# A change to a kernel

A Trainium2 kernel in Tile. Each change is traced through the code before it is run; then its result is given, and at the end why.

## The inputs

From the reference program:

~~~python
D_MODEL = 1024
BATCH = 1
SEQ = 512
DEPTH = 2
GRID_W = 64
CTX_LEN = 256
N_HEADS = 8
HEAD_DIM = 64
V_DIM = 2 * HEAD_DIM
QK_W = N_HEADS * 2 * HEAD_DIM
ATTN_W = N_HEADS * V_DIM
Q_BLOCK = 128
ROPE_BASE = 10000.0
ROPE_AXIS_DIM = HEAD_DIM // 2
SSM_W = D_MODEL // 2
SSM_GROUP = 16
SSM_GROUPS = SSM_W // SSM_GROUP
SSM_STATE = 64
N_GROUPS = 4
EXPERTS_PER_GROUP = 8
N_EXPERTS = N_GROUPS * EXPERTS_PER_GROUP
TOP_K = 2
EXPERT_HIDDEN = D_MODEL // 2
MOE_BLOCK = 128
KVU_W = QK_W + ATTN_W + SSM_W
IN_W = KVU_W + QK_W + 2 * D_MODEL
ALPHA = (2.0 * DEPTH) ** 0.25
BETA = (8.0 * DEPTH) ** -0.25
LN_EPS = 1e-5
MOD_INIT = 0.5
kernel_name = 'hybrid_diffattn_s5_hmoe_prefix_trunk'
~~~

The reference program's inputs, by name, type and shape:

~~~text
x: float32 [1, 512, 1024]
c: float32 [1, 1024]
ctx: float32 [1, 256, 1024]
c_ctx: float32 [1024]
w_mod: float32 [2, 1024, 6144]
b_mod: float32 [2, 6144]
w_in: float32 [2, 1024, 5632]
lam_q1: float32 [2, 64]
lam_k1: float32 [2, 64]
lam_q2: float32 [2, 64]
lam_k2: float32 [2, 64]
subln_g: float32 [2, 128]
ssm_a_re: float32 [2, 2, 32, 64]
ssm_a_im: float32 [2, 2, 32, 64]
ssm_log_dt: float32 [2, 2, 32]
ssm_b_re: float32 [2, 2, 32, 64, 16]
ssm_b_im: float32 [2, 2, 32, 64, 16]
ssm_c_re: float32 [2, 2, 32, 16, 64]
ssm_c_im: float32 [2, 2, 32, 16, 64]
ssm_d: float32 [2, 512]
w_glu: float32 [2, 512, 512]
b_glu: float32 [2, 512]
w_pa: float32 [2, 1024, 1024]
w_ps: float32 [2, 512, 1024]
w_o: float32 [2, 1024, 1024]
ln1_g: float32 [2, 1024]
ln1_b: float32 [2, 1024]
router_g_w: float32 [2, 1024, 4]
router_g_b: float32 [2, 4]
router_e_w: float32 [2, 1024, 32]
router_e_b: float32 [2, 32]
moe_w1: float32 [2, 32, 1024, 512]
moe_w3: float32 [2, 32, 1024, 512]
moe_w2: float32 [2, 32, 512, 1024]
ln2_g: float32 [2, 1024]
ln2_b: float32 [2, 1024]
~~~

## The kernel

This version passes the check below. Parts that the changes do not touch are left out, as marked.

~~~python
import math
from contextlib import ExitStack
from itertools import chain
import numpy as np
import concourse.bass as bass
from concourse import mybir
F32 = mybir.dt.float32
F32R = mybir.dt.float32r
I32 = mybir.dt.int32
AF = mybir.ActivationFunctionType
ALU = mybir.AluOpType
AX = mybir.AxisListType
PSUM = bass.MemoryType.PSUM
DRAM = bass.MemoryType.DRAM
P = 128
D = 1024
LAT = 512
CTX = 256
TOK = LAT + CTX
DEPTH = 2
NH = 8
G = 32
NST = 64
GC = 16
STEP = 8
NBLK = TOK // STEP
NCTXB = CTX // STEP
NE = 32
FF = 512
LN_EPS = 1e-5
SMALL = 64
BIG = 128
MAXBIG = (23, 15)
NCH = tuple(NE + b for b in MAXBIG)
ALPHA = (2.0 * DEPTH) ** 0.25
GELU_C = math.sqrt(2.0 / math.pi)
TWO_PI_1 = 6.28125
TWO_PI_2 = 0.0019350051879882812
TWO_PI_3 = 2.0 * math.pi - 6.28125 - 0.0019350051879882812
ROUND = 12582912.0
CHAN = list(range(2, 10)) + [10 + 3 * j + i for j in range(4) for i in range(2)]
def _layout(inp):
    a = {}
    c = np.ascontiguousarray
# ... lines 45 to 51 stand in the diff
    wk, wv, wu, wq, wga, wgs = np.split(w, [1024, 2048, 2560, 3584, 4608], axis=2)
    def pairs(t):
        return t.reshape(DEPTH, D, 4, 4, 2, 2, 16).transpose(0, 1, 2, 5, 3, 4, 6).reshape(DEPTH, D, 4, 256)
    cols = [wu.reshape(DEPTH, D, 2, 256), wga.reshape(DEPTH, D, 4, 256), wgs.reshape(DEPTH, D, 4, 256)]
    kq = [pairs(wk), pairs(wq), wv.reshape(DEPTH, D, 4, 256)]
    cols.append(np.stack(kq, axis=3).reshape(DEPTH, D, 12, 256))
    w = np.concatenate(cols, axis=2)
    w = w.reshape(DEPTH, 8, P, 22, 256).transpose(0, 3, 2, 1, 4)
    a["w_in"] = c(w.reshape(DEPTH, 22, P, 2048))
    w = w[:, CHAN].reshape(DEPTH, len(CHAN), P, 8, 2, P).transpose(0, 1, 4, 2, 3, 5)
    a["w_in"][:, CHAN] = w.reshape(DEPTH, len(CHAN), 2, P, 1024).transpose(0, 1, 3, 2, 4).reshape(DEPTH, len(CHAN), P, 2048)
    a["lam"] = c(np.stack([inp["lam_q1"], inp["lam_k1"], inp["lam_q2"], inp["lam_k2"]], axis=1))
    a["subln"] = c(inp["subln_g"].reshape(DEPTH, P, 1))
    for n in ("a_re", "a_im"):
        a["s_" + n] = c(inp["ssm_" + n].transpose(0, 1, 3, 2).reshape(DEPTH, P, G))
    a["s_dt"] = c(inp["ssm_log_dt"])
    for n in ("b_re", "b_im"):
        a["s_" + n] = c(inp["ssm_" + n].transpose(0, 1, 3, 2, 4).reshape(DEPTH, P, G * GC))
    for n in ("c_re", "c_im"):
        a["s_" + n] = c(inp["ssm_" + n].transpose(0, 1, 4, 2, 3).reshape(DEPTH, P, G * GC))
    a["s_d"] = c(inp["ssm_d"].reshape(DEPTH, 8, 4, GC).transpose(0, 2, 3, 1))
    for n, kk in (("w_glu", 4), ("w_ps", 4), ("w_pa", 8)):
        nn = inp[n].shape[2] // P
        t = inp[n].reshape(DEPTH, kk, P, nn, P).transpose(0, 3, 2, 1, 4)
        if kk == 4:
            t = t.reshape(DEPTH, nn // 2, 2, P, 4, P).transpose(0, 1, 3, 2, 4, 5)
        a[n] = c(t.reshape(DEPTH, -1, P, 8 * P))
    a["w_o"] = c(inp["w_o"].reshape(DEPTH, 8, P, 4, 256).transpose(0, 3, 2, 1, 4).reshape(DEPTH, 4, P, 2048))
    a["b_glu"] = c(inp["b_glu"].reshape(DEPTH, 4, P).transpose(0, 2, 1))
    for n in ("ln1_g", "ln1_b", "ln2_g", "ln2_b"):
        a[n] = c(inp[n])
    rw = np.concatenate([inp["router_g_w"], inp["router_e_w"]], axis=2)
    a["rw"] = c(rw.reshape(DEPTH, 8, P, 36).transpose(0, 2, 1, 3).reshape(DEPTH, P, 8 * 36))
    a["rb"] = c(np.concatenate([inp["router_g_b"], inp["router_e_b"]], axis=1))
    for n in ("moe_w1", "moe_w3", "moe_w2"):
        a[n] = c(inp[n])
# ... lines 88 to 104 left out
    row = np.repeat(np.arange(rows, dtype=f32), 64)
    col = np.tile(np.arange(64, dtype=f32), rows)
    inv = f32(1.0) / (f32(10000.0) ** (np.arange(0, 32, 2, dtype=f32) / f32(32)))
    ang = np.concatenate([row[:, None] * inv, col[:, None] * inv], axis=-1).T
# ... lines 109 to 111 left out
def bc(ap, shape):
    return ap.to_broadcast(shape)
class Tags:
    def __init__(self, pool, bufs):
        self.p, self.bufs = pool, bufs
    def tile(self, shape, dtype, name, tag, bufs=None):
        return self.p.tile(shape, dtype, name=name, tag=tag, bufs=bufs or self.bufs[tag])
class Trunk:
    def __init__(self, ctx, tc, a):
# ... lines 121 to 123 left out
        self.cp = ctx.enter_context(tc.tile_pool(name="cp", reuse_waits="tile", bufs=1))
        self.dp = ctx.enter_context(tc.tile_pool(name="dp", reuse_waits="tile", bufs=1, space=DRAM))
# ... lines 126 to 130 left out
        self.ident, self.tri, self.sel2, self.eye16 = k[:, 0:128], k[:, 128:256], k[:, 256:258], k[:, 272:288]
# ... lines 132 to 137 left out
        self.d_mod = dp.tile([DEPTH, 2, 6 * D], F32, name="d_mod")
# ... lines 139 to 144 left out
        self.d_h = [dp.tile([n, D], F32, name=f"d_h{l}") for l, n in enumerate((TOK, LAT))]
        self.d_f = [dp.tile([2 * n, D], F32, name=f"d_f{l}") for l, n in enumerate((TOK, LAT))]
        self.nsplit = 0
    def pool(self, es, name, bufs=1, **kw):
        if "space" not in kw:
            kw["reuse_waits"] = "tile"
        return es.enter_context(self.tc.tile_pool(name=name, bufs=bufs, **kw))
    def fill(self, n=1):
        while n and self.fillers:
            try:
                next(self.fillers[0])
                n -= 1
            except StopIteration:
                self.fillers.pop(0)
    def split(self, hi, lo, src, eng=None):
        nc = self.nc
        nc.scalar.activation(hi, src, AF.Copy)
        (eng or nc.gpsimd).tensor_tensor(lo, src, hi.bitcast(F32), op=ALU.subtract)
    def exp(self, pool, x):
        v = self.nc.vector
        shp = [x.shape[0], x.shape[1]]
        n, r = (pool.tile(shp, F32, name=t, tag=t) for t in ("exp_n", "exp_r"))
        ni = pool.tile(shp, I32, name="exp_i", tag="exp_i")
        v.tensor_scalar(x, x, 88.0, -110.0, ALU.min, ALU.max)
        v.tensor_scalar(n, x, 1.0 / math.log(2.0), ROUND, ALU.mult, ALU.add)
        v.tensor_scalar(n, n, ROUND, -127.0, ALU.subtract, ALU.max)
        v.scalar_tensor_tensor(r, n, -0.693359375, x, ALU.mult, ALU.add)
        v.scalar_tensor_tensor(r, n, 2.12194440054690583e-4, r, ALU.mult, ALU.add)
        v.tensor_scalar(n, n, 127.0, 8388608.0, ALU.add, ALU.mult)
        v.tensor_copy(ni, n)
        v.tensor_scalar(x, r, 1.0 / 5040, None, ALU.mult)
        for k in (720, 120, 24, 6, 2, 1):
            v.scalar_tensor_tensor(x, x, 1.0 / k, r, ALU.add, ALU.mult)
        v.scalar_tensor_tensor(x, x, 1.0, ni.bitcast(F32), ALU.add, ALU.mult)
    def mod_init(self, l0_only=False):
        nc, cp, a = self.nc, self.cp, self.a
        cr = cp.tile([P, 2, 8], F32, name="cr")
        nc.sync.dma_start(cr, a["c"].rearrange("v (p k) -> p v k", k=8))
        th = cp.tile([P, 2, 8], F32, name="cth")
        nc.scalar.activation(th, cr, AF.Tanh, scale=0.5)
        nc.vector.tensor_scalar(th, th, 0.5, 0.5, ALU.mult, ALU.add)
        self.cv = cp.tile([P, 8, 32], F32, name="cv")
        nc.vector.memset(self.cv, 0.0)
        nc.vector.tensor_tensor(self.cv[:, :, 0:2].rearrange("p k v -> p v k"), cr, th, op=ALU.mult)
        self.modc, self.bmc = [], []
        for l in range(DEPTH):
            self.modc.append(cp.tile([P, 16, 2], F32, name=f"modc{l}"))
            b = cp.tile([P, 16], F32, name=f"bmc{l}")
# ... lines 193 to 252 stand in the diff
            yield
    def make_hx(self, l):
        nc, a, pp = self.nc, self.a, self.pp
        self.hh = self.hp.tile([P, 8, TOK], F32R, name="hh")
        self.hl = self.hp.tile([P, 8, TOK], F32R, name="hl")
        xs = []
        for t in range(6):
            x = self.xp.tile([P, D], F32, name=f"x{t}", tag=f"x{t}")
            if l == 0:
                src = a["ctx"][t * P:(t + 1) * P] if t < 2 else a["x"][(t - 2) * P:(t - 1) * P]
            else:
                src = self.d_x[1][t * P:(t + 1) * P]
            nc.sync.dma_start(x, src)
            xs.append(x)
        for k in range(8):
            h = self.xp.tile([P, TOK], F32, name="h32", tag="h32", bufs=2)
            pc = pp.tile([P, 512], F32, name="tc", tag="pj")
            for t in range(2):
                nc.tensor.transpose(pc[:, t * P:(t + 1) * P], xs[t][:, k * P:(k + 1) * P], self.ident)
            pl = pp.tile([P, 512], F32, name="tl", tag="pj")
            for t in range(4):
                nc.tensor.transpose(pl[:, t * P:(t + 1) * P], xs[2 + t][:, k * P:(k + 1) * P], self.ident)
            m = self.modc[l]
            nc.vector.tensor_scalar(h[:, 0:CTX], pc[:, 0:CTX], m[:, 8 + k, 1:2], m[:, k, 1:2], ALU.mult, ALU.add)
            nc.vector.tensor_scalar(h[:, CTX:TOK], pl, m[:, 8 + k, 0:1], m[:, k, 0:1], ALU.mult, ALU.add)
            self.split(self.hh[:, k], self.hl[:, k], h, nc.vector if k % 2 else nc.gpsimd)
    def w_chunk(self, src, pool=None, tag="w{}"):
        nc = self.nc
        hi, lo = [], []
        n = 256
        for h in range(src.shape[1] // 1024):
            raw = self.wr.tile([P, 4, 256], F32, name="raw", tag="raw")
            nc.sync.dma_start(raw.rearrange("p k c -> p (k c)"), src[:, h * 1024:(h + 1) * 1024])
            wh = (pool or self.wp).tile([P, 4, 256], F32R, name="wh", tag=tag.format("h", h))
            wl = (pool or self.wp).tile([P, 4, 256], F32R, name="wl", tag=tag.format("l", h))
            self.split(wh, wl, raw)
            hi += [wh[:, k] for k in range(4)]
            lo += [wl[:, k] for k in range(4)]
        return hi, lo
# ... lines 292 to 294 left out
        nc.tensor.matmul(ps, ah, bh, start=first, stop=False)
        nc.tensor.matmul(ps, ah, bl, start=False, stop=False)
        nc.tensor.matmul(ps, al, bh, start=False, stop=last)
    def proj_t(self, ps, w, lo, hi):
        for k in range(8):
            self.mm3(ps, (w[0][k], w[1][k]), (self.hh[:, k, lo:hi], self.hl[:, k, lo:hi]), k == 0, k == 7)
# ... lines 301 to 304 left out
    def ssm_params(self, l):
# ... lines 306 to 310 left out
        are, aim, dt = t32("are"), t32("aim"), t32("dt")
        nc.scalar.dma_start(are, a["s_a_re"][l])
        nc.scalar.dma_start(aim, a["s_a_im"][l])
        for d in range(2):
            nc.scalar.dma_start(dt[64 * d:64 * d + 64], a["s_dt"][l, d:d + 1].to_broadcast([64, G]))
# ... lines 316 to 322 left out
        v.tensor_tensor(er, are, dt, op=ALU.mult)
# ... lines 324 to 345 left out
        v.tensor_tensor(t1, are, are, op=ALU.mult)
# ... lines 347 to 351 left out
        v.tensor_tensor(t1, am, are, op=ALU.mult)
# ... lines 353 to 367 left out
        for h in (1, 2, 4):
            yr, yi = (bc(t[:, h:h + 1], [P, h, G]) for t in (pr, pi))
# ... lines 370 to 377 left out
        for i, t in enumerate((pr, pi)):
# ... lines 379 to 384 left out
            self.p9.append(p9)
            self.pw.append(pw)
# ... lines 387 to 390 left out
        frb, fib = bc(fr[:, :, None], [P, G, GC]), bc(fi[:, :, None], [P, G, GC])
# ... lines 392 to 395 left out
    def ssm_in(self, ch, eng):
        nc, pp, st = self.nc, self.pp, self.st
# ... lines 398 to 401 left out
        x = [bc(self.bb[i][:, g0:g0 + 4, None, :], shp) for i in range(2)]
        y = [bc(self.pw[i][:, :, g0:g0 + 4].rearrange("p s g -> p g s")[:, :, :, None], shp) for i in range(2)]
        self.cmul(W[0], W[1], x[0], x[1], y[0], y[1], tmp, eng)
        B = []
        for i in range(2):
# ... lines 407 to 411 left out
            B.append(b)
        return B
    def ssm_v(self, ch, B):
        nc, pp = self.nc, self.pp
# ... lines 416 to 437 left out
    def ssm_kern(self, ch, eng):
        nc, pp, st = self.nc, self.pp, self.st
# ... lines 440 to 443 left out
        x = [bc(self.cm[i][:, g0:g0 + 4, None, :], shp) for i in range(2)]
        y = [bc(self.p9[i][:, :, g0:g0 + 4].rearrange("p s g -> p g s")[:, :, :, None], shp) for i in range(2)]
# ... lines 446 to 455 left out
        ps = pp.tile([P, 512], F32, name="Lps", tag="s")
# ... lines 457 to 470 left out
        nc, pp, st = self.nc, self.pp, self.st
# ... lines 472 to 480 left out
        ps = pp.tile([P, 512], F32, name="Yps", tag="s")
# ... lines 482 to 497 left out
        nc, pp = self.nc, self.pp
# ... lines 499 to 508 left out
        ps = self.pp.tile([P, 512], F32, name="Ups", tag="s")
        uj = st.tile([NBLK, 8, 64], F32, name="uj", tag="uj", bufs=2)
        nc.sync.dma_start(uj, self.d_u.rearrange("(j s) n -> j s n", s=8)[:, :, 64 * ch:64 * ch + 64])
        ug = st.tile([NBLK, 4, 8, GC], F32, name="ug", tag="ug", bufs=2)
        nc.gpsimd.tensor_copy(ug.rearrange("p g s c -> p s g c"), uj.rearrange("p s (g c) -> p s g c", c=GC))
        for g in range(4):
            nc.tensor.transpose(ps[:, g * NBLK:(g + 1) * NBLK], ug[:, g].rearrange("p s c -> p (s c)"), self.ident[0:NBLK, 0:NBLK])
        nc.vector.tensor_copy(self.U[:, 4 * ch:4 * ch + 4].rearrange("p g j -> p (g j)"), ps[:, 0:4 * NBLK])
    def mixers(self, l, own):
        nc, a, tc, pool = self.nc, self.a, self.tc, self.pool
        lo = self.segs(l)[0][0]
        with ExitStack() as es:
            self.pp = Tags(pool(es, "pp1", space=PSUM), {"pj": 3, "s": 3, "T": 1, "O": 1})
            self.mtags = "T", "O"
            self.gp = pool(es, "gp")
            with ExitStack() as e1:
                self.sp = pool(e1, "ssm_p")
                with ExitStack() as et:
                    self.spt = pool(et, "ssm_pt", side="right")
                    self.ssm_params(l)
                self.sd = self.sp.tile([P, 8], F32, name="sd")
                nc.vector.memset(self.sd, 0.0)
                for j in range(4):
                    nc.scalar.dma_start(self.sd[32 * j:32 * j + GC], a["s_d"][l, j])
                eu = pool(e1, "ssm_u")
                with ExitStack() as e2:
                    self.st = pool(e2, "ssm_t", side="right")
                    engs = [nc.gpsimd if ch in (2, 5, 7) else nc.vector for ch in range(8)]
                    B = [self.ssm_in(ch, engs[ch]) for ch in range(3)]
                    with ExitStack() as ex:
# ... lines 539 to 553 stand in the diff
                    self.fill(1)
                    for ch in range(8):
                        self.u_turn(ch)
                        self.ssm_v(ch, B[ch])
                        self.fill(ch % 2)
                self.st = st = pool(e1, "ssm_o", side="right")
                self.gbufs = 3
                self.E = [st.tile([P, 4, 15, GC], F32, name=f"E{i}") for i in range(2)]
                for t in self.E:
                    nc.gpsimd.memset(t, 0.0)
                K = [self.ssm_kern(ch, nc.gpsimd) for ch in range(2)]
                self.ssm_scan(nc.vector)
                K.append(self.ssm_kern(2, nc.gpsimd))
                self.fill(7)
                for ct in range(4):
                    Yj = st.tile([NBLK, 8, P], F32, name="Yj", tag="Yj")
                    for h in range(2):
                        ch = 2 * ct + h
                        if ch + 3 < 8:
                            K.append(self.ssm_kern(ch + 3, nc.gpsimd if ch == 2 else nc.vector))
                        self.ssm_out(ch, *K[ch], Yj[:, :, 64 * h:64 * h + 64])
                        self.fill(1)
                    y = st.tile([P, NBLK, 8], F32, name="y", tag="y")
                    for sh in range(2):
                        ps = self.pp.tile([P, 512], F32, name="ytp", tag="s")
                        for s in range(4):
                            nc.tensor.transpose(ps[:, s * NBLK:(s + 1) * NBLK], Yj[:, 4 * sh + s], self.ident[0:NBLK, 0:NBLK])
                        nc.scalar.copy(y[:, :, 4 * sh:4 * sh + 4].rearrange("p j s -> p s j"), ps[:, 0:4 * NBLK].rearrange("p (s j) -> p s j", s=4))
                    y = y.rearrange("p j s -> p (j s)")[:, lo:]
                    t = st.tile([P, TOK], F32, name="yt", tag="yt")
                    self.gelu(y, t[:, lo:])
                    nc.sync.dma_start(self.d_y[ct][:, lo:], y)
# ... lines 586 to 594 stand in the diff
    def gates(self, l):
        nc, a = self.nc, self.a
        lo = self.segs(l)[0][0]
        for q, n4 in ((q, n4) for q in (1, 0) for n4 in range(4)):
            for n in range(2):
                w = self.w_pair(a["w_in"][l, 2 + 4 * q + n4][:, n * 1024:(n + 1) * 1024])
                g = self.gp.tile([P, TOK], F32, name="gt", tag="gt", bufs=1)
                for s0, s1 in self.segs(l):
                    ps = self.pp.tile([P, 512], F32, name="gps", tag="pj")
                    self.proj_t(ps[:, 0:s1 - s0], w, s0, s1)
                    nc.scalar.activation(g[:, s0:s1], ps[:, 0:s1 - s0], AF.Tanh, scale=0.5)
                nc.gpsimd.tensor_scalar(g[:, lo:], g[:, lo:], 0.5, 0.5, ALU.mult, ALU.add)
                nc.sync.dma_start(self.d_gate[q, 2 * n4 + n][:, lo:], g[:, lo:])
                yield
    def lam(self, l, lam_init):
        nc, ap = self.nc, self.ap
        r = ap.tile([P, 4, 64], F32, name="lamr")
        nc.scalar.dma_start(r.rearrange("p i d -> p (i d)"), self.a["lam"][l].rearrange("i d -> (i d)")[None, :].to_broadcast([P, 256]))
        e = ap.tile([P, 2], F32, name="lame")
        pr = ap.tile([P, 2, 64], F32, name="lamp")
        rr = r.rearrange("p (i t) d -> p i t d", t=2)
        nc.vector.tensor_tensor(pr, rr[:, :, 0], rr[:, :, 1], op=ALU.mult)
        nc.vector.tensor_reduce(e, pr, axis=AX.X, op=ALU.add)
        self.exp(ap, e)
        self.lamc = ap.tile([P, 1], F32, name="lamc")
        nc.vector.tensor_tensor(self.lamc, e[:, 0:1], e[:, 1:2], op=ALU.subtract)
        nc.vector.tensor_scalar(self.lamc, self.lamc, lam_init, None, ALU.add)
    def w_load(self):
        if self.wsrc:
            raw = self.wr.tile([P, 1024], F32, name="raw", tag="raw")
            self.nc.sync.dma_start(raw, self.wsrc.pop(0))
            self.wraw.append(raw)
    def w_split(self):
        if self.wraw:
            wh = self.wp.tile([P, 1024], F32R, name="wh", tag="wh")
            wl = self.wp.tile([P, 1024], F32R, name="wl", tag="wl")
            self.split(wh, wl, self.wraw.pop(0))
            self.wready.append((wh, wl))
            self.w_load()
    def w_views(self, n):
        wh, wl = self.wready.pop(0)
        return [[t[:, i * n:(i + 1) * n] for i in range(1024 // n)] for t in (wh, wl)]
# ... lines 637 to 640 left out
    def group(self, l, j):
        nc, pp, bp = self.nc, self.pp, self.bp
        cos, sin = self.rope[:, 0], self.rope[:, 1]
        self.parts[j] = {}
        for which in "kq":
            sc = 0.125 if which == "q" else 1.0
            lo = CTX if which == "q" and l == DEPTH - 1 else 0
            hi = [bp.tile([P, TOK], F32R, name=f"fh{n}", tag=f"fh{n}", bufs=2) for n in range(2)]
            lw = [bp.tile([P, TOK], F32R, name=f"fl{n}", tag=f"fl{n}", bufs=2) for n in range(2)]
            f, t = ([bp.tile([P, LAT], F32, name=f"{m}{n}", tag=f"{m}{n}") for n in range(2)] for m in ("f", "rt"))
            for n in range(2):
                w = self.w_views(P)
                p_ = pp.tile([P, 512], F32, name="qkps", tag="pj")
                for k in range(8):
                    self.mm3(p_, (w[0][k], w[1][k]), (self.hh[:, k, CTX:], self.hl[:, k, CTX:]), k == 0, k == 7)
                    if k == 3:
                        yield
# ... lines 658 to 661 left out
                yield
                nc.vector.scalar_tensor_tensor(f[n], p_, sc, cos, ALU.mult, ALU.mult)
                nc.vector.scalar_tensor_tensor(t[1 - n], p_, sc, sin, ALU.mult, ALU.mult)
                if lo == 0:
                    p_ = pp.tile([P, 512], F32, name="qkpc", tag="pj")[:, 0:CTX]
                    self.proj_t(p_, w, 0, CTX)
                    yield
                    nc.scalar.activation(hi[n][:, 0:CTX], p_, AF.Copy, scale=sc)
                    nc.vector.scalar_tensor_tensor(lw[n][:, 0:CTX], p_, sc, hi[n][:, 0:CTX].bitcast(F32), ALU.mult, ALU.subtract)
            for n in range(2):
                nc.gpsimd.tensor_tensor(f[n], f[n], t[n], op=ALU.subtract if n == 0 else ALU.add)
            self.later += [lambda n=n, hi=hi, lw=lw, f=f: self.split(hi[n][:, CTX:], lw[n][:, CTX:], f[n], nc.vector if n else nc.gpsimd) for n in range(2)]
            self.parts[j][which] = hi, lw
        w = [a + b for a, b in zip(self.w_views(256), self.w_views(256))]
        v = [[bp.tile([P, 6, P], F32R, name=n, tag=n, bufs=3) for n in ("vh", "vl")] for h in range(2)]
        self.parts[j]["v"] = v
        for t in range(6):
# ... lines 679 to 682 left out
            yield
# ... lines 684 to 686 left out
    def stack(self, l, h):
        nc, bp = self.nc, self.bp
        (kh, kl), (qh, ql) = (self.parts[h // 2][n] for n in "kq")
        lo = CTX if l == DEPTH - 1 else 0
        out = []
        for name, src, lo in (("KH", kh + kh, 0), ("KL", kl + kl, 0), ("Q", qh + ql, lo)):
            t = bp.tile([P, 2, TOK], F32R, name=name, tag=name, bufs=2)
# ... lines 694 to 697 left out
            out.append(t)
        self.heads[h] = out
    def attention(self, l, lam_init, eh, ea):
        nc, a = self.nc, self.a
        with ExitStack() as es:
            pp = self.pp = Tags(self.pool(es, "pp2", space=PSUM), {"pj": 2, "S": 2, "T": 1, "O": 1})
            self.mtags = "pj", "pj"
            bp = self.bp = self.ap = self.pool(es, "bp")
            self.rope = bp.tile([P, 2, LAT], F32, name="rope")
            nc.sync.dma_start(self.rope, a["rope"])
            self.lam(l, lam_init)
            sub = bp.tile([P, 1], F32, name="sub")
            nc.scalar.dma_start(sub, a["subln"][l])
            nc.vector.tensor_scalar(sub, sub, 1.0 - lam_init, None, ALU.mult)
            es.enter_context(self.tc.manual_schedule())
            self.heads, self.parts = {}, {}
            self.wsrc = [a["w_in"][l, 10 + 3 * j + c][:, n * 1024:(n + 1) * 1024] for j in range(4) for c in (0, 1, 2) for n in range(2)]
            self.wraw, self.wready, self.later = [], [], []
            self.w_load()
            self.w_load()
            self.w_split()
            for _ in self.group(l, 0):
                pass
            self.tick()
            self.stack(l, 0)
            self.stack(l, 1)
            units = []
            for h in range(NH):
                for t0, nk in ((CTX, 6), (CTX + 256, 6)) + (((0, 2),) if l < DEPTH - 1 else ()):
# ... lines 727 to 733 stand in the diff
                if i == 0:
                    for _ in more or ():
                        pass
                    if j == 3:
                        eh.close()
                        at = self.pool(ea, "at", side="right")
                        self.ath, self.atl = (at.tile([P, 8, TOK], F32R, name=n) for n in ("ath", "atl"))
                    more = self.group(l, j + 1) if j < 3 else self.heads_back(l) if j == 3 else iter(())
                half, nq = per // 2, 12 if l == 0 else 10
                if j >= 3:
                    steps = 2
                elif i < half:
                    steps = (i + 1) * nq // half - i * nq // half
                else:
                    k = i - half
                    steps = 5 * k // (half - 1) - 5 * (k - 1) // (half - 1) if k else 0
                cur = self.scores(p, s) if p else None
                if done:
                    self.values(done)
                if last:
                    self.norm2(last, sub)
                if steps > 0:
                    next(more, None)
                if cur:
# ... lines 758 to 769 stand in the diff
                if p and s == 1 and p is units[(p["h"] + 1) * per // 2 - 1][0] and p["h"] + 2 < NH:
                    while "q" not in self.parts[p["h"] // 2 + 1]:
# ... lines 772 to 779 stand in the diff
        q0, nkey = p["t0"] + s * P, p["nk"] * P
        cur = {"pair": p, "s": s, "p": [], "z": [], "S": []}
        for m in range(2):
            S = self.pp.tile([P, 1024], F32, name="S", tag="S")
            for c0 in range(0, nkey, 512):
                c1 = min(c0 + 512, nkey)
                nc.tensor.matmul(S[:, c0:c1], Q[:, m, q0:q0 + P], KH[:, m, c0:c1], start=True, stop=False)
                nc.tensor.matmul(S[:, c0:c1], Q[:, m, q0:q0 + P], KL[:, m, c0:c1], start=False, stop=True)
            nm = bp.tile([P, 1], F32, name="nm", tag="nm", bufs=4)
            nc.vector.tensor_reduce(nm, S[:, 0:nkey], axis=AX.X, op=ALU.max, negate=True)
            e = bp.tile([P, TOK], F32, name=f"p{m}", tag=f"p{m}", bufs=2 - m)
            z = bp.tile([P, 1], F32, name="z", tag="z", bufs=4)
            nc.scalar.activation(e[:, 0:nkey], S[:, 0:nkey], AF.Exp, bias=nm, accum_out=z)
            cur["p"].append(e[:, 0:nkey])
            cur["z"].append(z)
            cur["S"].append(S)
        return cur
    def soften(self, cur):
        nc, bp = self.nc, self.bp
        (p0, p1), r = cur["p"], []
        for m in range(2):
            r.append(bp.tile([P, 1], F32, name="rz", tag="rz", bufs=4))
            nc.vector.reciprocal(r[m], cur["z"][m])
        nc.vector.tensor_tensor(r[1], r[1], self.lamc, op=ALU.mult)
        nc.vector.tensor_scalar(p1, p1, r[1], None, ALU.mult)
        nc.vector.scalar_tensor_tensor(p0, p0, r[0], p1, ALU.mult, ALU.subtract)
    def turn(self, u, cur):
        nc, bp, p, s = self.nc, self.bp, u["pair"], u["s"]
        if s == 0:
            p["ah"] = bp.tile([P, 6, 256], F32R, name="ah", tag="ah")
            p["al"] = bp.tile([P, 6, 256], F32R, name="al", tag="al")
        for k0 in range(0, p["nk"], 4):
# ... lines 812 to 814 left out
            else:
                T = u["S"][1][:, 768:1024] if cur is None else cur["S"][1][:, 768:1024]
# ... lines 817 to 820 left out
    def values(self, p):
        nc, bp = self.nc, self.bp
# ... lines 823 to 826 left out
        p["o"] = bp.tile([P, 256], F32, name="o", tag="o")
        p["sq"] = bp.tile([P, 256], F32, name="sq", tag="sq")
        nc.scalar.copy(p["o"], O[:, 0:256])
        nc.scalar.activation(p["sq"], O[:, 0:256], AF.Square)
    def norm1(self, p):
# ... lines 832 to 834 left out
        r = self.bp.tile([P, 2], F32, name="hr", tag="hr", bufs=2)
        nc.vector.tensor_scalar(r, O[:, 256:258], 1.0 / P, LN_EPS, ALU.mult, ALU.add)
        nc.gpsimd.tensor_tensor(r, r, bc(self.mhalf, [P, 2]), op=ALU.pow)
# ... lines 838 to 847 left out
    def heads_back(self, l):
        lo = self.segs(l)[0][0]
        for h in range(6):
            o = self.bp.tile([P, TOK], F32, name="oh", tag="fh0", bufs=2)
            self.nc.sync.dma_start(o[:, lo:], self.d_o[h][:, lo:])
            yield
# ... lines 854 to 856 left out
    def row(self, pool, name, src, tag=None):
        t = pool.tile([P, D], F32, name=name, tag=tag or name)
        self.nc.sync.dma_start(t, src.to_broadcast([P, D]))
        return t
    def modrow(self, pool, l, v, sec, name, tag=None):
        return self.row(pool, name, self.d_mod[l][v:v + 1, sec * D:(sec + 1) * D], tag)
    def w_pair(self, src):
        nc = self.nc
        raw = self.wr.tile([P, 8, P], F32, name="raw", tag="raw")
        nc.sync.dma_start(raw.rearrange("p k c -> p (k c)"), src)
        wh = self.wp.tile([P, 8, P], F32R, name="wh", tag="wh")
        wl = self.wp.tile([P, 8, P], F32R, name="wl", tag="wl")
        self.split(wh, wl, raw)
        return [wh[:, k] for k in range(8)], [wl[:, k] for k in range(8)]
    def glu(self, l):
        nc, pp, a = self.nc, self.pp, self.a
        with ExitStack() as es:
# ... lines 874 to 880 left out
            for ct in range(4):
# ... lines 882 to 884 left out
                gs.append(y)
# ... lines 886 to 898 left out
            for n in range(8):
                if n % 2 == 0:
                    w = self.w_pair(a["w_ps"][l, n // 2])
                    self.fill(1)
# ... lines 903 to 912 left out
        nc, pp, a = self.nc, self.pp, self.a
        lo = self.segs(l)[0][0]
# ... lines 915 to 942 left out
    def out_proj(self, l, g1, w):
        nc, pp, a, op = self.nc, self.pp, self.a, self.op
        tiles = list(range(6) if l == 0 else range(2, 6))
# ... lines 946 to 959 left out
        nc.sync.dma_start(rb, a["rb"][l:l + 1].to_broadcast([P, 36]))
        lng = self.row(op, "lng", a["ln1_g"][l:l + 1])
        lnb = self.row(op, "lnb", a["ln1_b"][l:l + 1])
# ... lines 963 to 1004 left out
            for t in tiles[0:2]:
                chunk(c, t)
        for i, t in enumerate(tiles):
            if i >= 2:
                load(t)
            for c in range(0 if i >= 2 else 2, 4):
                chunk(c, t)
            if i:
                finish(tiles[i - 1])
        finish(tiles[-1])
        self.lgs = lgs
    def merge(self, l, ea):
        with ExitStack() as es:
            self.pp = Tags(self.pool(es, "pp3", space=PSUM), {"pj": 4, "T": 2, "O": 2})
            wo = self.pool(es, "wo")
            mm = self.pool(es, "mm")
            self.mh = mm.tile([P, 8, TOK], F32R, name="mh")
            self.ml = mm.tile([P, 8, TOK], F32R, name="ml")
            self.branches(l)
            w = [self.w_chunk(self.a["w_o"][l, c], wo, f"wo{c}" + "{}{}") for c in range(2)]
            g1 = {v: self.modrow(wo, l, v, 2, f"g1{v}") for v in ((1, 0) if l == 0 else (0,))}
            ea.close()
            self.op = self.pool(es, "op", side="right")
            self.out_proj(l, g1, w)
    def dense(self, l, lam_init, alone=False):
        own = l == 0 or alone
        with ExitStack() as es, ExitStack() as ea, ExitStack() as eh:
            self.wr = self.pool(es, "wr", 2)
            self.wp = self.pool(es, "wp", 3)
# ... lines 1034 to 1041 stand in the diff
        nc, pp, rp, rt = self.nc, self.pp, self.rp, self.rt
        v = nc.vector
        nt = 6 if l == 0 else 4
        lg = self.lgs[:, 6 - nt:6]
        el = lg[:, :, 4:36].rearrange("p t (g e) -> p t g e", e=8)
        def tl(shape, name, pool=None, dt=F32):
            return (pool or rt).tile([P] + list(shape), dt, name=name)
        def first_max(vals, n, name, pool=None):
            m = tl([nt], name + "m", pool)
            v.tensor_reduce(m, vals, axis=AX.X, op=ALU.max)
            c = tl([nt, n], name + "c")
            v.tensor_tensor(c, vals, bc(m[:, :, None], [P, nt, n]), op=ALU.is_equal)
            v.scalar_tensor_tensor(c, c, -1000.0, bc(self.iota[:, None, 0:n], [P, nt, n]), ALU.mult, ALU.add)
            mi = tl([nt], name + "i")
            v.tensor_reduce(mi, c, axis=AX.X, op=ALU.min)
            v.tensor_tensor(c, c, bc(mi[:, :, None], [P, nt, n]), op=ALU.is_equal)
            return m, c
        gm, G_ = first_max(lg[:, :, 0:4], 4, "rg")
        t4 = tl([nt, 4, 8], "t4")
        v.tensor_tensor(t4, el, bc(G_[:, :, :, None], [P, nt, 4, 8]), op=ALU.mult)
        es = tl([nt, 8], "es")
        v.tensor_reduce(es, t4.rearrange("p t g e -> p t e g"), axis=AX.X, op=ALU.add)
        m1, O1 = first_max(es, 8, "r1")
        es2 = tl([nt, 8], "es2")
        v.scalar_tensor_tensor(es2, O1, -3.0e38, es, ALU.mult, ALU.add)
        m2, O2 = first_max(es2, 8, "r2")
        E = []
        for i, O in enumerate((O1, O2)):
            e = tl([nt, 4, 8], f"E{i}")
            v.tensor_tensor(e, bc(G_[:, :, :, None], [P, nt, 4, 8]), bc(O[:, :, None, :], [P, nt, 4, 8]), op=ALU.mult)
            E.append(e.rearrange("p t g e -> p t (g e)"))
# ... lines 1073 to 1093 left out
        for i in range(2):
            v.tensor_tensor_scan(inc[:, i], bc(self.ones[:, 0:1], [P, NE]), R[:, 2 * i], 0.0, ALU.mult, ALU.add)
# ... lines 1096 to 1103 left out
        v.tensor_tensor(pb, pos[:, 0:n_].rearrange("p (t e) -> p t e", e=NE), bc(base[:, None, :], [P, nt, NE]), op=ALU.add)
# ... lines 1105 to 1108 left out
        hi, lo, tid = tl([2, nt], "hi"), tl([2, nt], "lo"), tl([nt], "tid")
        v.tensor_scalar(hi, sl, 0.5, 1.0 / P, ALU.add, ALU.mult)
        v.tensor_scalar(hi, hi, 0.5, ROUND, ALU.subtract, ALU.add)
        v.tensor_scalar(hi, hi, ROUND, None, ALU.subtract)
        v.scalar_tensor_tensor(lo, hi, -float(P), sl, ALU.mult, ALU.add)
# ... lines 1114 to 1116 left out
        for i in range(2):
            for t in range(nt):
# ... lines 1119 to 1121 left out
                v.tensor_scalar(oh[:, 0], self.iota[:, 0:nch], hi[:, i, t:t + 1], tid[:, t:t + 1], ALU.is_equal, ALU.mult)
                v.tensor_scalar(oh[:, 1], self.iota[:, 0:nch], hi[:, i, t:t + 1], -float((2 - i) * nt * P), ALU.is_equal, ALU.mult)
# ... lines 1124 to 1159 left out
        v.tensor_tensor(ge.rearrange("p (t g) -> p t g", g=4), lg[:, :, 0:4], bc(gm[:, :, None], [P, nt, 4]), op=ALU.subtract)
# ... lines 1161 to 1170 left out
    def experts(self, l):
        nc, tc, pp, a = self.nc, self.tc, self.pp, self.a
# ... lines 1173 to 1176 left out
        S = SMALL
        def load(i, hi, engines=None):
            kw = {} if engines is None else {"engines": engines}
            return nc.values_load(self.regs[0:1, i:i + 1], min_val=0, max_val=hi, skip_runtime_bounds_check_because=why, **kw)
        ns, nb, nm, npair = load(o, NE), load(o + 1, nbig), load(o + 2, NE), load(o + 3, nbig)
        wk = self.wk
        AH, AL, W = ({n: [self.Ap.tile([P, 2048], dt, name=f"{t}{n}_{h}") for h in range(2)] for n in "132"}
# ... lines 1184 to 1186 left out
        xT = wk.tile([P, 8, S], F32, name="xT")
# ... lines 1188 to 1207 left out
        def xsmall(i):
            r = slice(S * (i % 2), S * (i % 2) + S)
# ... lines 1210 to 1216 left out
        def turn_small(i):
            if i < NE:
                x, ident = xsmall(i)
                xp = pp.tile([P, 512], F32, name="xp", tag="x")
                for k in range(8):
                    nc.tensor.transpose(xp[:, k * S:(k + 1) * S], x[:, k * P:(k + 1) * P], ident)
# ... lines 1223 to 1231 left out
        class Small:
            def __init__(me, i):
                me.i = i
            def h(me):
                hp = []
                for n in range(2):
                    h = pp.tile([P, 512], F32, name="hs", tag=f"hs{n}")
                    for k in range(8):
                        for j in range(2):
                            f0 = (k % 4) * 512 + j * 256
                            nc.tensor.matmul(h[S * j:S * j + S, 0:256], xT[:, k], W["13"[n]][k // 4][:, f0:f0 + 256], start=k == 0, stop=k == 7)
                    hp.append(h[:, 0:256])
# ... lines 1244 to 1251 left out
            def gt(me):
# ... lines 1253 to 1255 left out
                me.gT = wk.tile([P, 4, S], F32, name="gT", tag="gT", bufs=1)
                nc.vector.tensor_copy(me.gT.rearrange("p k s -> p (k s)"), gp[:, 0:4 * S])
            def y(me):
                yp = pp.tile([P, 1024], F32, name="yp", tag="y")
                for kt in range(4):
                    for j in range(2):
                        f0 = (kt % 2) * D + j * 512
                        nc.tensor.matmul(yp[S * j:S * j + S, 0:512], me.gT[:, (kt % 2) * 2 + kt // 2], W["2"][kt // 2][:, f0:f0 + 512], start=kt == 0, stop=kt == 3)
                y = wk.tile([P, D], F32, name="y", tag="y", bufs=1)
                nc.scalar.copy(y[0:S, 0:512], yp[0:S, 0:512])
                nc.vector.tensor_copy(y[0:S, 512:1024], yp[S:2 * S, 0:512])
                scatter(y, me.i, S)
        class Big:
            def __init__(me, i):
                me.i = i
            def h(me):
                hp = []
                for q, n in enumerate("13"):
# ... lines 1274 to 1278 left out
                    hp.append(h)
# ... lines 1280 to 1362 left out
    def combine(self, l, out):
        nc, a, cb = self.nc, self.a, self.cb
        tiles = list(range(6)) if l == 0 else list(range(2, 6))
        g2, lng, lnb = self.rows2
        for i, t in enumerate(tiles):
# ... lines 1368 to 1370 left out
            for c in range(2):
                yc = cb.tile([P, D], F32, name=f"cy{c}", tag=f"cy{c}", bufs=6)
                nc.sync.dma_start(yc, self.d_f[l][(c * len(tiles) + i) * P:(c * len(tiles) + i + 1) * P])
                y.append(yc)
# ... lines 1375 to 1384 left out
    def moe(self, l, out):
        tc = self.tc
        with ExitStack() as es:
            self.rp = es.enter_context(tc.tile_pool(name="rp2", reuse_waits="tile", bufs=1))
            with ExitStack() as e2:
                self.pp = e2.enter_context(tc.tile_pool(name="ppm", reuse_waits="tile", bufs=1, space=PSUM))
# ... lines 1391 to 1395 left out
                self.rows2 = g2, *(self.row(self.rp, n, self.a[n][l:l + 1]) for n in ("ln2_g", "ln2_b"))
# ... lines 1397 to 1400 left out
    def trunk(self, out):
        for l in range(DEPTH):
# ... lines 1403 to 1411 left out
def kernel(**inputs):
# ... lines 1413 to 1424 left out
    return r.results[0]["out_0_dram"].reshape(1, LAT, D)
~~~

## The check

Each version is built for the chip and then run in the instruction-level simulator with its race detector on. The run must end, and the outputs must be finite and agree with the reference within bounds. A version can fail by a data race, a semaphore race, a deadlock, NaN or inf, wrong values, a read of memory that it has not written, or a refusal by the build. The simulator fills memory that was never written with NaN and refuses most reads of bytes that still belong to an earlier tile. Tile gives a tile its slot at its first write; tiles of one tag take their slots in the order in which the code first writes them, while other ready work may be reordered; a deadlock over slots is found when the kernel is built.

## Change 1, to the kernel above

~~~diff
--- before.py
+++ after.py
@@ -45,7 +45,7 @@
     a["x"] = c(inp["x"].reshape(LAT, D))
     a["ctx"] = c(inp["ctx"].reshape(CTX, D))
     a["c"] = c(np.stack([inp["c"].reshape(D), inp["c_ctx"]]))
-    a["w_mod"] = c(inp["w_mod"].reshape(DEPTH, P, 8, 24, 256).transpose(0, 3, 1, 2, 4).reshape(DEPTH, 24, P, 2048))
+    a["w_mod"] = c(inp["w_mod"].reshape(DEPTH, P, 8, 48, P).transpose(0, 3, 1, 2, 4).reshape(DEPTH, 48, P, 1024))
     a["b_mod"] = c(inp["b_mod"])
     a["b_modc"] = c(inp["b_mod"].reshape(DEPTH, 48, P).transpose(0, 2, 1))
     w = inp["w_in"]
@@ -193,60 +193,33 @@
             nc.sync.dma_start(b, a["b_modc"][l][:, 0:16])
             nc.vector.tensor_scalar(b[:, 8:16], b[:, 8:16], 1.0, None, ALU.add)
             self.bmc.append(b)
-    def mod_chunk(self, l, n):
-        nc, a = self.nc, self.a
-        raws = []
-        for h in range(2):
-            raw = self.wr.tile([P, 4, 256], F32, name="raw", tag="raw")
-            nc.sync.dma_start(raw, a["w_mod"][l, n][:, h * 1024:(h + 1) * 1024].rearrange("p (k c) -> p k c", c=256))
-            raws.append(raw)
-        ps = self.pp.tile([P, 512], F32, name="mps", tag=self.mtags[0])
+    def mod_load(self, l, n, raw):
+        self.nc.sync.dma_start(raw, self.a["w_mod"][l, n].rearrange("p (k c) -> p k c", c=P))
+    def mod_sums(self, raw, ps):
+        nc = self.nc
         for k in range(8):
             j = k % 4
-            nc.tensor.matmul(ps[32 * j:32 * j + 32, 0:256], self.cv[:, k, :], raws[k // 4][:, k % 4], start=k < 4, stop=k >= 4)
-        part = self.mp.tile([P, 256], F32, name="mpart", tag="mpart")
-        nc.vector.tensor_copy(part, ps[:, 0:256])
-        self.mod_out(l, n, part, self.pp.tile([P, 512], F32, name="mpc", tag=self.mtags[1]))
-    def mod_pipe(self, l, lo, hi):
-        nc, a = self.nc, self.a
-        raws, before = [], None
-        for n in range(lo, hi + 3):
-            if n < hi:
-                r = []
-                for h, tag in enumerate(("wh", "wl")):
-                    r.append(self.wp.tile([P, 4, 256], F32, name="mraw", tag=tag))
-                    nc.sync.dma_start(r[h], a["w_mod"][l, n][:, h * 1024:(h + 1) * 1024].rearrange("p (k c) -> p k c", c=256))
-                raws.append((n, r))
-            if len(raws) > 2 or n >= hi:
-                cur = raws.pop(0) if raws else None
-                if cur:
-                    m, r = cur
-                    ps = self.pp.tile([P, 512], F32, name="mps", tag=self.mtags[0])
-                    for k in range(8):
-                        j = k % 4
-                        nc.tensor.matmul(ps[32 * j:32 * j + 32, 0:256], self.cv[:, k, :], r[k // 4][:, k % 4], start=k < 4, stop=k >= 4)
-                if before:
-                    self.mod_out(l, *before)
-                before = None
-                if cur:
-                    part = self.mp.tile([P, 256], F32, name="mpart", tag="mpart")
-                    nc.vector.tensor_copy(part, ps[:, 0:256])
-                    before = m, part, ps[:, 256:512]
-            yield
+            nc.tensor.matmul(ps[32 * j:32 * j + 32, 0:P], self.cv[:, k, :], raw[:, k], start=k < 4, stop=k >= 4)
+        part = self.mp.tile([P, P], F32, name="mpart", tag="mpart")
+        nc.vector.tensor_copy(part, ps[:, 0:P])
+        return part
     def mod_out(self, l, n, part, pc):
         nc, a = self.nc, self.a
-        if n < 8:
-            for h in range(2):
-                nc.tensor.matmul(pc[:, 2 * h:2 * h + 2], part[:, h * 128:(h + 1) * 128], self.sel2, start=True, stop=True)
-            nc.vector.tensor_tensor(self.modc[l][:, 2 * n:2 * n + 2], pc[:, 0:4].rearrange("p (h v) -> p h v", v=2),
-                                    bc(self.bmc[l][:, 2 * n:2 * n + 2, None], [P, 2, 2]), op=ALU.add)
+        if n < 16:
+            nc.tensor.matmul(pc[:, 0:2], part, self.sel2, start=True, stop=True)
+            nc.vector.tensor_tensor(self.modc[l][:, n], pc[:, 0:2], bc(self.bmc[l][:, n:n + 1], [P, 2]), op=ALU.add)
         else:
-            bt = self.mp.tile([2, 256], F32, name="mbt", tag="mbt")
-            nc.sync.dma_start(bt, a["b_mod"][l:l + 1, n * 256:(n + 1) * 256].to_broadcast([2, 256]))
-            nc.tensor.matmul(pc[0:2, 0:256], self.sel2, part, start=True, stop=True)
-            row = self.mp.tile([2, 256], F32, name="mrow", tag="mrow")
-            nc.vector.scalar_tensor_tensor(row, pc[0:2, 0:256], 1.0 if 16 <= n < 20 else 0.0, bt, ALU.add, ALU.add)
-            nc.sync.dma_start(self.d_mod[l][:, n * 256:(n + 1) * 256], row)
+            row = self.mp.tile([2, P], F32, name="mrow", tag="mrow")
+            nc.sync.dma_start(row, a["b_mod"][l:l + 1, n * P:(n + 1) * P].to_broadcast([2, P]))
+            nc.tensor.matmul(pc[0:2, 0:P], self.sel2, part, start=True, stop=True)
+            nc.vector.scalar_tensor_tensor(row, pc[0:2, 0:P], 1.0 if 32 <= n < 40 else 0.0, row, ALU.add, ALU.add)
+            nc.sync.dma_start(self.d_mod[l][:, n * P:(n + 1) * P], row)
+    def mod_chunk(self, l, n):
+        raw = self.wr.tile([P, 8, P], F32, name="raw", tag="raw")
+        self.mod_load(l, n, raw)
+        ps = self.pp.tile([P, 512], F32, name="mps", tag=self.mtags[0])
+        part = self.mod_sums(raw, ps)
+        self.mod_out(l, n, part, self.pp.tile([P, 512], F32, name="mpc", tag=self.mtags[1]))
     def mod_chunks(self, l, lo, hi):
         for n in range(lo, hi):
             self.mod_chunk(l, n)
@@ -539,15 +512,13 @@
                         self.xp = pool(ex, "xp", side="right")
                         if own:
                             self.mod_init()
-                            for n in range(8):
+                            for n in range(16):
                                 self.mod_chunk(l, n)
                         self.make_hx(l)
                     self.U = eu.tile([P, G, NBLK], F32, name="U")
                     self.V = pool(e1, "ssm_v").tile([P, 2, G, NBLK], F32, name="V")
                     self.u_proj(l)
-                    mods = [self.mod_chunks(l, 8, 24)] if own else []
-                    if l == 0:
-                        mods.append(self.mod_chunks(1, 0, 8))
+                    mods = [self.mod_chunks(l, 16, 48)] if own else []
                     self.fillers = [self.both(self.gates(l), chain(*mods))]
                     for ch in range(3, 8):
                         B.append(self.ssm_in(ch, engs[ch]))
@@ -586,9 +557,8 @@
             self.glu(l)
     @staticmethod
     def both(a, b):
-        for i, _ in enumerate(a):
-            next(b, None)
-            if i % 2:
+        for _ in a:
+            for _ in range(3):
                 next(b, None)
             yield
         yield from b
@@ -727,7 +697,13 @@
                     pair = {"h": h, "t0": t0, "nk": nk}
                     units += [(pair, 0), (pair, 1)]
             per = len(units) // 4
-            more, quota = None, 0
+            more, mods = None, list(range(48)) if l == 0 else []
+            def next_raw():
+                if mods:
+                    raw = mods.pop(0), bp.tile([P, 8, P], F32, name="mraw", tag="mraw")
+                    self.mod_load(1, *raw)
+                    return raw
+            raw = next_raw()
             prev = done = last = None
             for u, (p, s) in enumerate(units + [(None, 0)] * 4):
                 j, i = divmod(u, per)
@@ -758,12 +734,15 @@
                     self.soften(cur)
                 if done:
                     self.norm1(done)
+                if raw:
+                    part = self.mod_sums(raw[1], cur["S"][0][:, 768:896])
                 if prev:
                     self.turn(prev, cur)
                 for _ in range(steps - 1):
                     next(more, None)
-                if j >= 3:
-                    self.fill(2)
+                if raw:
+                    self.mod_out(1, raw[0], part, cur["S"][0][:, 896:1024])
+                raw = next_raw()
                 last = done
                 done = prev["pair"] if prev and prev["s"] == 1 else None
                 prev = cur
@@ -772,8 +751,6 @@
                         next(more)
                     self.tick()
                     self.stack(l, p["h"] + 2)
-            while self.fillers:
-                self.fill(1)
     def scores(self, p, s):
         nc, bp = self.nc, self.bp
         KH, KL, Q = self.heads[p["h"]]
@@ -1034,8 +1011,6 @@
             self.mp = self.pool(es, "mp", 1)
             self.hp = self.pool(eh, "hp", side="right")
             self.mixers(l, own)
-            if l == 0:
-                self.fillers.append(self.mod_pipe(1, 8, 24))
             self.attention(l, lam_init, eh, ea)
             self.merge(l, ea)
     def route(self, l):
~~~

### Trace

1. Hunks in order.
 - `_layout`: `w_mod` becomes [DEPTH, 48, P, 1024], i.e. 48 chunks of 128 columns.
 - `mod_load`, `mod_sums`, `mod_out` and `mod_chunk` replace the 256-wide `mod_chunk` and `mod_pipe`. `mpart` and `mrow` shrink, and `mbt` goes.
 - `mixers`: 16 early chunks, then `mod_chunks(l, 16, 48)`. Layer 1's chunks leave this phase.
 - `both`: three steps of `b` for each gate.
 - `attention`: a list `mods` of 48 and a tile `mraw` in `bp`. Sums go to `cur["S"][0][:, 768:896]`, the second product to `[:, 896:1024]`. The filler drains go.
 - `dense`: `mod_pipe` is no longer appended.

2. Layout. `reshape(DEPTH, P, 8, 48, P).transpose(0, 3, 1, 2, 4)` gives [l, chunk, p, k, c], with input row p*8+k and column chunk*128+c. `mod_load` views 1024 as (k c) with c=128, so `raw[:, k]` is [128, 128]. `cr` is loaded as `"v (p k) -> p v k"`, the same row order, so `self.cv[:, k, :]` pairs with `raw[:, k]`. The `wr` tile [P, 8, P] is 4096 bytes, equal to the old [P, 4, 256] raw.

3. Sums. k=0..3 write quadrants 0..3 with start, and k=4..7 add to the same quadrants. Does one quadrant's start clear another's bits? The Trainium skill's PSUM page states that the clear covers a bank times only the quadrants written. Quadrant j is cleared by k=j alone and then added to by k=j+4. All 128 partitions of 128 columns are written before `tensor_copy(part, ps[:, 0:P])`. The output starts at 32j with M=32, and K is the full 128, so these are column tiles and not row tiles.

4. Output indices. n<16 covers columns 0..2047: `modc[l][:, n]` is [P, 2], `pc[:, 0:2]` is [P, 2], and `bmc[:, n:n+1]` is broadcast to [P, 2]. `bmc[8:16]` already carries the +1 for columns 1024..2047. For n=16 the row goes to columns 2048:2176, and for n=47 to 6016:6144, which is 6*D. The +1 for `32 <= n < 40` is columns 4096..5119, equal to the old 16..19 at width 256. The vector operations have one PSUM input each.

5. `row` in place. The bias DMA writes `row`, then `scalar_tensor_tensor(row, pc[0:2, 0:P], ..., row, ...)` reads and overwrites it at the same addresses, then a DMA stores it. Can the next chunk's bias land early? `mrow` has one slot in `mp`, so the next tile waits for the store of the last. The chain is load, vector, store, next load: it has no cycle. `mpart` likewise waits only for the earlier `sel2` matmul.

6. Mixers counts. For l=0, 16 early chunks fill every column of `modc[0]` before `make_hx`. `mods` then has 32 chunks. `gates` yields 2*4*2=16 times. Three per gate: after gate 10, 30; at gate 11 the last two, and the third `next(b, None)` gives None. For l=1, `chain()` is empty and there are 16 gates only.

7. Are the gates finished, now that attention drains nothing? The printed fills are `self.fill(1)` once, `fill(ch % 2)` four effective, `fill(7)`, and eight `fill(1)` in the ct loop: 20 before `glu`. Sixteen yields consume 16, and the 17th request meets StopIteration and pops the generator. `fill` then ends because `self.fillers` is empty. So no gate or `d_mod[0]` row is left to run against closed pools.

8. Attention loop. For l=0 there are 8 heads * 3 pairs * 2 = 48 units, per=12. Before the loop chunk 0 is loaded. At u=0 it is summed and output, and chunk 1 is loaded. At u=24 chunk 24 is used and 25 loaded. At u=47 chunk 47 is used and `mods` is empty, so `raw` is None. At u=48..51 `cur` is None, and `if raw` is false. Thus `cur["S"]` is never indexed on None. For l=1, `mods` is [] and raw is always None.

9. Does `S[0][:, 768:]` clash with scores? S is [P, 1024], two banks; columns 512:1024 are the second. With nkey=768 the score groups on 512:768 end with stop=True before `mod_sums`, so clearing that bank's bits breaks no open group. The data in 512:768 are not overwritten. The reduce and Exp read `S[:, 0:nkey]`, touching both banks; Tile orders same-bank accesses of two engines within one tensor, so the PE writes wait for them. With nkey=256 those reads stay in the first bank.

10. Does `turn` clash? It uses `cur["S"][1][:, 768:1024]`, or `u["S"][1]` when cur is None, which is the other slot. The first-group branch is in lines left out; the printed branch does not touch S[0]. `mod_out` writes 896:1024 with start, after `part` has been copied out of 768:896; the vector read and that matmul share a bank of one tile and are ordered. The clear drops only bits of finished sums.

11. Slots under `manual_schedule`. The next unit's `scores` takes S m=0 after `mod_out` in program order, so S[0]'s last accessor precedes it. PE order is scores, sums, turn, output, next scores; each wait points at an earlier instruction on ACT or Vector. `mraw` has one slot: its next DMA follows this chunk's eight matmuls. On the sync queue that DMA may wait, but only for earlier work. No cycle appears.

12. Readers of layer 1. `modc[1]` chunks 0..15 are written in units 0..15 and read by `make_hx(1)`, `d_mod[1]` rows by units 16..47 and read by `modrow` in layer 1. `modc[1]` and `bmc[1]` come from `mod_init` in `cp`, and `cv` lives in `cp` too. Nothing printed still calls `mod_pipe`.

13. Space in attention, bytes per partition. `hp` 49152 (the later `ath`/`atl` are the same size), `wp` 24576, `wr` 8192. In `bp`: rope 4096, fh/fl 24576, f/rt 8192, v 18432, KH/KL/Q 36864, p0/p1 9216, ah/al 12288, o/sq 2048, lam 1536: 117248. `mraw` adds 4096. `mp` falls from 3072 to 1024. Sum: 204288, against about 212992 usable. `cp` shows `k` of at least 1152, `cv` 1024 and a few hundred more; the rest of `cp` stands in lines left out. Net growth is 2048. The printed part fits, but the total cannot be closed exactly.

14. Weighing. The riskiest new access is the pair of products in the spare columns of `S[0]`; it is closed by the stop=True score groups, Tile's same-bank ordering and `turn` using `S[1]`. The chunk count of 48 meets 48 units exactly, and 20 fills exceed 17. The remaining doubt is space, with a small net growth. The forecast is that it passes.

Verdict before the run: it passes the check (chance of passing: 86 in 100).

### Result

The version passed the check.

## Why change 1 passed

A near version deadlocked:

~~~text
DeadlockException: Deadlock detected!
Tile mps_5195 (needed by I-5196, InstMatmult from kernel.py::226) is waiting for a slot of tag 'pj' of pool 'pp2' (bufs=2); all of that tag's slots are held by mps_4980, qkps_5131.
Tile mraw_5200 (needed by I-5201, InstDMACopy from kernel.py::233) is waiting for a slot of tag 'mraw' (without tag= or offset=, a tile's tag is its name) of pool 'bp' (bufs=1); all of that tag's slots are held by mraw_5074.
If the tiles on a line above must be live at the same time, raise bufs= for their tag or give some of them another tag.
  line 1418, in kernel: with tile.TileContext(nc) as tc:
~~~

From that version to this one (the hunks that bear on the fault; 5 others are left out):

~~~diff
--- before.py
+++ after.py
@@ -194,57 +194,31 @@
             nc.vector.tensor_scalar(b[:, 8:16], b[:, 8:16], 1.0, None, ALU.add)
             self.bmc.append(b)
-    def mod_chunk(self, l, n):
-        nc, a = self.nc, self.a
-        raws = []
-        for h in range(2):
-            raw = self.wr.tile([P, 4, 256], F32, name="raw", tag="raw")
-            nc.sync.dma_start(raw, a["w_mod"][l, n][:, h * 1024:(h + 1) * 1024].rearrange("p (k c) -> p k c", c=256))
-            raws.append(raw)
-        ps = self.pp.tile([P, 512], F32, name="mps", tag=self.mtags[0])
+    def mod_load(self, l, n, raw):
+        self.nc.sync.dma_start(raw, self.a["w_mod"][l, n].rearrange("p (k c) -> p k c", c=P))
+    def mod_sums(self, raw, ps):
+        nc = self.nc
         for k in range(8):
             j = k % 4
-            nc.tensor.matmul(ps[32 * j:32 * j + 32, 0:256], self.cv[:, k, :], raws[k // 4][:, k % 4], start=k < 4, stop=k >= 4)
-        part = self.mp.tile([P, 256], F32, name="mpart", tag="mpart")
-        nc.vector.tensor_copy(part, ps[:, 0:256])
-        self.mod_out(l, n, part, self.pp.tile([P, 512], F32, name="mpc", tag=self.mtags[1]))
-    def mod_pipe(self, l, lo, hi):
-        nc, a = self.nc, self.a
-        raw = done = ready = ps = None
-        for n in range(2 * lo, 2 * hi + 3):
-            if ready:
-                self.mod_out(l, *ready)
-            if done:
-                part = self.mp.tile([P, 256], F32, name="mpart", tag="mpart")
-                nc.vector.tensor_copy(part, done[1][:, 0:256])
-            ready = (done[0], part, done[1][:, 256:512]) if done else None
-            done = None
-            if raw:
-                i, h = divmod(n - 1, 2)
-                if h == 0:
-                    ps = self.pp.tile([P, 512], F32, name="mps", tag=self.mtags[0])
-                for j in range(4):
-                    nc.tensor.matmul(ps[32 * j:32 * j + 32, 0:256], self.cv[:, 4 * h + j, :], raw[:, j], start=h == 0, stop=h == 1)
-                if h == 1:
-                    done = i, ps
-            raw = None
-            if n < 2 * hi:
-                i, h = divmod(n, 2)
-                raw = self.bp.tile([P, 4, 256], F32, name="mraw", tag="mraw")
-                nc.sync.dma_start(raw, a["w_mod"][l, i][:, h * 1024:(h + 1) * 1024].rearrange("p (k c) -> p k c", c=256))
-            yield
+            nc.tensor.matmul(ps[32 * j:32 * j + 32, 0:P], self.cv[:, k, :], raw[:, k], start=k < 4, stop=k >= 4)
+        part = self.mp.tile([P, P], F32, name="mpart", tag="mpart")
+        nc.vector.tensor_copy(part, ps[:, 0:P])
+        return part
     def mod_out(self, l, n, part, pc):
         nc, a = self.nc, self.a
-        if n < 8:
-            for h in range(2):
-                nc.tensor.matmul(pc[:, 2 * h:2 * h + 2], part[:, h * 128:(h + 1) * 128], self.sel2, start=True, stop=True)
-            nc.vector.tensor_tensor(self.modc[l][:, 2 * n:2 * n + 2], pc[:, 0:4].rearrange("p (h v) -> p h v", v=2),
-                                    bc(self.bmc[l][:, 2 * n:2 * n + 2, None], [P, 2, 2]), op=ALU.add)
+        if n < 16:
+            nc.tensor.matmul(pc[:, 0:2], part, self.sel2, start=True, stop=True)
+            nc.vector.tensor_tensor(self.modc[l][:, n], pc[:, 0:2], bc(self.bmc[l][:, n:n + 1], [P, 2]), op=ALU.add)
         else:
-            bt = self.mp.tile([2, 256], F32, name="mbt", tag="mbt")
-            nc.sync.dma_start(bt, a["b_mod"][l:l + 1, n * 256:(n + 1) * 256].to_broadcast([2, 256]))
-            nc.tensor.matmul(pc[0:2, 0:256], self.sel2, part, start=True, stop=True)
-            row = self.mp.tile([2, 256], F32, name="mrow", tag="mrow")
-            nc.vector.scalar_tensor_tensor(row, pc[0:2, 0:256], 1.0 if 16 <= n < 20 else 0.0, bt, ALU.add, ALU.add)
-            nc.sync.dma_start(self.d_mod[l][:, n * 256:(n + 1) * 256], row)
+            row = self.mp.tile([2, P], F32, name="mrow", tag="mrow")
+            nc.sync.dma_start(row, a["b_mod"][l:l + 1, n * P:(n + 1) * P].to_broadcast([2, P]))
+            nc.tensor.matmul(pc[0:2, 0:P], self.sel2, part, start=True, stop=True)
+            nc.vector.scalar_tensor_tensor(row, pc[0:2, 0:P], 1.0 if 32 <= n < 40 else 0.0, row, ALU.add, ALU.add)
+            nc.sync.dma_start(self.d_mod[l][:, n * P:(n + 1) * P], row)
+    def mod_chunk(self, l, n):
+        raw = self.wr.tile([P, 8, P], F32, name="raw", tag="raw")
+        self.mod_load(l, n, raw)
+        ps = self.pp.tile([P, 512], F32, name="mps", tag=self.mtags[0])
+        part = self.mod_sums(raw, ps)
+        self.mod_out(l, n, part, self.pp.tile([P, 512], F32, name="mpc", tag=self.mtags[1]))
     def mod_chunks(self, l, lo, hi):
         for n in range(lo, hi):
@@ -725,5 +698,11 @@
                     units += [(pair, 0), (pair, 1)]
             per = len(units) // 4
-            more, quota = None, 0
+            more, mods = None, list(range(48)) if l == 0 else []
+            def next_raw():
+                if mods:
+                    raw = mods.pop(0), bp.tile([P, 8, P], F32, name="mraw", tag="mraw")
+                    self.mod_load(1, *raw)
+                    return raw
+            raw = next_raw()
             prev = done = last = None
             for u, (p, s) in enumerate(units + [(None, 0)] * 4):
@@ -756,9 +735,13 @@
                 if done:
                     self.norm1(done)
+                if raw:
+                    part = self.mod_sums(raw[1], cur["S"][0][:, 768:896])
                 if prev:
                     self.turn(prev, cur)
                 for _ in range(steps - 1):
                     next(more, None)
-                self.fill(1)
+                if raw:
+                    self.mod_out(1, raw[0], part, cur["S"][0][:, 896:1024])
+                raw = next_raw()
                 last = done
                 done = prev["pair"] if prev and prev["s"] == 1 else None
@@ -1031,6 +1012,4 @@
             self.hp = self.pool(eh, "hp", side="right")
             self.mixers(l, own)
-            if l == 0:
-                self.fillers.append(self.mod_pipe(1, 0, 24))
             self.attention(l, lam_init, eh, ea)
             self.merge(l, ea)
~~~

The easiest place to break was slot order in attention, where PSUM tag `pj` has two slots and `manual_schedule` is in force. In the near version `mod_pipe` took each `mps` from `pj` and kept it across fills. Its next `mps` was first written before the `mod_out` that last used the previous one, and `group` holds `qkps` across its yields. The message names that: `mps_5195` waits while `mps_4980` and `qkps_5131` hold both slots. Likely each holder's last use was ordered behind the stuck matmul, and the matmul reading `mraw_5074` was stuck too, so `mraw_5200` could not load.

The modulation work in the new loop asks for no `pj` slot; only `group` still does. `self.mod_sums(raw[1], cur["S"][0][:, 768:896])` and `self.mod_out(1, raw[0], part, cur["S"][0][:, 896:1024])` use spare columns of a tile the unit already holds, and both stand in the same trip. `raw = next_raw()` follows the eight matmuls, so `mraw` needs one slot.

Those columns are free: scores cover at most 0:768, their groups end with `stop=True`, and the printed branch of `turn` uses `S[1]`. The rule, from the message and Tile's slot order: a holder's last use must not be ordered, as under `manual_schedule`, behind the request waiting for its slot, unless another slot of the tag can come free.

On a chip. No chip run of this version is shown, and a pass in the simulator leaves that open.

The trace in hindsight. The forecast was right. Step 11 decided it, with steps 8 to 10 on the trip count and the spare columns. Step 11 is false in "each wait points at an earlier instruction on ACT or Vector": the sums also wait for the `mraw` load, a DMA from `nc.sync`, though it too is issued earlier, in the trip before or, for chunk 0, ahead of the loop. It also did not say that the modulation work in attention requests no `pj` slot, the difference the near run shows. The counts recount correctly: 48 chunks on 48 units, 20 fills against 17 needed, 204288 bytes. The pass settles the open space total of step 13. Step 10 rested on the left-out branch of `turn`, and step 13 on the left-out rest of `cp`; the pass is consistent with both.

To carry over. When background work is threaded into a manually scheduled loop, check for every slot it requests that the holders' last uses come earlier in the code, counting generators suspended at a `yield`; borrowing unused columns of a tile already held in the same trip avoids the request.
